# A change to a kernel

A Trainium2 kernel in raw Bass. Each change is traced through the code before it is run; then its result is given, and at the end why.

## The inputs

From the reference program:

~~~python
D_MODEL = 2048
BATCH = 1
SEQ = 256
DEPTH = 1
N_HEADS_ATTN = 8
HEAD_DIM = 128
N_IDX_HEADS = 16
IDX_DIM = 64
TOPK_MAX = 256
Q_BLOCK = 128
N_RET_HEADS = 8
RET_QK_DIM = 128
RET_V_DIM = 256
RET_CHUNK = 128
N_MEM = 256
N_MEM_HEADS = 4
MEM_HEAD_DIM = 256
D_FF = -(-8 * D_MODEL // (3 * 256)) * 256
ROPE_THETA = 10000.0
EPS = 1e-6
N_BRANCHES = 3
A_WIDTH = N_HEADS_ATTN * HEAD_DIM
IDX_Q_WIDTH = N_IDX_HEADS * IDX_DIM
RET_QK_WIDTH = N_RET_HEADS * RET_QK_DIM
RET_V_WIDTH = N_RET_HEADS * RET_V_DIM
MEM_WIDTH = N_MEM_HEADS * MEM_HEAD_DIM
COL_SIZES = (A_WIDTH, A_WIDTH, A_WIDTH, IDX_Q_WIDTH, IDX_DIM, N_IDX_HEADS,
             RET_QK_WIDTH, RET_QK_WIDTH, RET_V_WIDTH, RET_V_WIDTH, MEM_WIDTH, N_BRANCHES * D_MODEL)
COL_SPLITS = tuple(sum(COL_SIZES[:i + 1]) for i in range(len(COL_SIZES) - 1))
IN_COLS = sum(COL_SIZES)
DEPTH_2 = 2
N_A = DEPTH_2 // 2
N_B = DEPTH_2 - N_A
SSM_WIDTH = D_MODEL
SSM_GROUP = 16
SSM_GROUPS = SSM_WIDTH // SSM_GROUP
N_KV = 4
def setup_inputs(seed=0):
    out = dict(first_inputs(seed))
    for name, value in second_inputs(seed + 1).items():
        if name != "x":
            out[name + "_2"] = value
    return out
def setup_inputs(seed=0):
    import zlib
    import numpy as np
    out = dict(_drawn_inputs(seed))
    spreads = {}
    factors = {'g_mem': 6.442,
     'norm_g_2': 8.0,
     'mod_b_2': 8.0,
     'ssm_lam_re_2': 64.0,
     'ssm_lam_im_2': 3.712,
     'ssm_log_step_2': 4.01,
     'ssm_b_re_2': 5.117,
     'ssm_b_im_2': 4.981,
     'ssm_c_re_2': 5.218,
     'ssm_c_im_2': 5.082,
     'ssm_w_glu_2': 3.71,
     'ssm_b_glu_2': 8.0,
     'kv_norm_g_2': 8.0,
     'kv_mod_b_2': 8.0,
     'cmp_pe_2': 8.0,
     'cmp_w1_2': 2.725,
     'cmp_b1_2': 34.723,
     'cmp_b2_2': 64.0,
     'final_norm_g_2': 8.162}
    for name, (base, spread) in spreads.items():
        noise = np.random.default_rng([zlib.crc32(name.encode()), seed]).standard_normal(out[name].shape)
        drawn = base * np.exp(spread * noise) if base else spread * noise
        out[name] = __import__('jax').numpy.asarray(drawn.astype(out[name].dtype))
    for name, factor in factors.items():
        out[name] = (out[name] * factor).astype(out[name].dtype)
    return out
~~~

## The kernel

This version passes the check below. Parts that the changes do not touch are left out, as marked.

~~~python
from contextlib import ExitStack
import concourse.bass as bass
import numpy as np
from concourse import mybir
F32 = mybir.dt.float32
F32R = mybir.dt.float32r
I32 = mybir.dt.int32
ALU = mybir.AluOpType
ACT = mybir.ActivationFunctionType
AX = mybir.AxisListType.X
P = 128
S = 256
D = 2048
# ... lines 14 to 47 left out
def with_mods(units, pieces, clear):
    out, per = [], -(-len(units) // len(pieces))
    for n, piece in enumerate(pieces):
        part, done = units[n * per:(n + 1) * per], 0
# ... lines 52 to 59 left out
for _name, _units, _banks in PHASES:
    _list = [("unit", _name, _u) for _u in range(_units)]
    if _name == "ss":
        _list = [("unit", "su", 0)]
        for _u in range(1, _units // 2):
            _list += [("unit", "su", _u), ("unit", "sz", _u - 1)]
        _list += [("unit", "sz", _units // 2 - 1)]
# ... lines 67 to 105 left out
SSM_CHUNKS, PAIRS = D // P, 4
# ... lines 107 to 118 left out
S5_PAIRS = SSM_CHUNKS * PAIRS
# ... lines 120 to 131 left out
def spread(phase, tasks=()):
# ... lines 133 to 276 left out
class Steps:
    def __init__(self, eng, sem):
        self.eng, self.sem, self.n, self.i, self.stride = eng, sem, 0, None, 0
# ... lines 280 to 282 left out
    def wait(self):
        self.eng.wait_ge(self.sem, self.n if self.i is None else self.i * self.stride + self.n)
# ... lines 285 to 289 left out
def program(nc, A, out, x_kept):
    with ExitStack() as ctx:
        def sb(name, shape):
            return ctx.enter_context(nc.sbuf_tensor(name, shape, F32))
        def sem(name):
            return ctx.enter_context(nc.semaphore(name))
# ... lines 296 to 364 left out
        h3T, uT, zT = pair(0, 16), feats(48), pair(0, 64)
# ... lines 366 to 378 left out
        ssm_kept = nc.dram_tensor("ssm_kept", (SSM_CHUNKS, P, 1024), F32, kind="Internal").ap()
        a_wide = nc.dram_tensor("a_wide", (SSM_CHUNKS, P, 256), F32, kind="Internal").ap()
        frac_kept = nc.dram_tensor("frac_kept", (SSM_CHUNKS, P, 512), F32, kind="Internal").ap()
        turns_t, first_frac_t = (work[:, 5 + k, :].rearrange("p (q c) -> p q c", q=PAIRS) for k in range(2))
        frac_t, whole_t = (early[:, 512 * k:512 * k + 512].rearrange("p (q c) -> p q c", q=PAIRS) for k in range(2))
        ssm_u = [early[:, 1024 + 256 * b:1280 + 256 * b].rearrange("p (s c) -> p s c", s=2) for b in range(2)]
# ... lines 385 to 413 left out
        TMP = (4, 5, 6)
        def halves_of(ap):
            return ap.rearrange("p (t s) -> p t s", t=2)
        def both(x, j):
            return x[:, 2 * j:2 * j + 2, :].rearrange("p c t -> p (c t)")
        row, nsa_row = early[:, 0:D], area(8, D)
        def sums_of(piece):
            if piece < 2:
                return area(88, D)
            return early[:, 0:D] if piece < 7 else work[:, 0:4, :].rearrange("p b n -> p (b n)")
        pos_i = area(96, S).bitcast(I32)
        rope_pos, rope_ang, rope_k, rope_abs = area(97, S), [area(98, S), area(99, S)], area(100, S), area(101, S)
        s5_raw = area(102, 3 * 64).rearrange("p (k n) -> p k n", k=3)
        s5_dt, s5_thr, s5_sin, s5_sin2 = (area(103, 256)[:, 64 * k:64 * k + 64] for k in range(4))
        s5_tmp = [area(104, 320)[:, 64 * k:64 * k + 64] for k in range(5)]
        ret_stat = bn_all[:, :, :]
        def stream_bank(b):
            return psum[:, b % 4, :]
        def side_bank(n):
            return psum[:, 4 + n % 4, :]
        landed = [sem(f"ring_half{s}_landed") for s in range(2 * RING)]
        units_done, first_tile_done = sem("units_done"), sem("first_tile_done")
        hi_made = sem("hi_made")
        cut_done = sem("cut_done")
        rounded = sem("rounded")
        evacuated = [sem(f"stream_bank{b}_evacuated") for b in range(4)]
        side_done = sem("side_done")
        side_read = [sem(f"side_bank{b}_read") for b in range(4)]
        consts_landed, tables_landed, x_landed = sem("consts_landed"), sem("tables_landed"), sem("x_landed")
        mem_landed = [sem(f"mem_half{h}_landed") for h in range(2)]
        mem_factor = sem("mem_factor")
        decay_landed, rows_landed = sem("decay_landed"), sem("rows_landed")
        norm_squares, norm_mean, norm_root, norm_scaled = (sem("norm_" + n) for n in ("squares", "mean", "root", "scaled"))
        x1_factor = sem("x1_factor")
        roped, idx_added = sem("roped"), sem("idx_added")
        head_max, head_exp, head_prob = sem("head_max"), sem("head_exp"), sem("head_prob")
        ret_var, ret_root, ret_gated = sem("ret_var"), sem("ret_root"), sem("ret_gated")
        res_mean, res_root, res_added = sem("res_mean"), sem("res_root"), sem("res_added")
        act_ready, trig_done, s5_ready = sem("c_act_ready"), sem("trig_done"), sem("s5_ready")
        act_steps, dve_steps, pool_steps = sem("act_steps"), sem("dve_steps"), sem("pool_steps")
        ang_ready, rope_ready = sem("ang_ready"), sem("rope_ready")
# ... lines 455 to 461 stand in the diff
            sem("ssm_" + n) for n in ("fracs_kept", "first_frac", "frac_landed", "trig", "fall"))
        ssm_in_done, ssm_prod, ssm_back, ssm_direct, ssm_y = (
            sem("ssm_" + n) for n in ("in", "prod", "back", "direct", "y"))
        cmp_vblock, v_zero, o_added = sem("cmp_vblock"), sem("v_zero"), sem("o_added")
        out_ready, out_stored = sem("out_ready"), sem("out_stored")
        late_landed, y_hi, y_cut, hn_hi, hn_cut = (sem(n) for n in ("late_landed", "y_hi", "y_cut", "hn_hi", "hn_cut"))
        s5_raw_landed, x_again_landed, final_row_landed = sem("s5_raw_landed"), sem("x_again_landed"), sem("final_row_landed")
        consts_made, res_squares = sem("consts_made"), sem("res_squares")
        few_hi, few_cut = sem("few_hi"), sem("few_cut")
        wide_copied, rope_swapped, cin_made = (sem(n) for n in ("wide_copied", "rope_swapped", "cin_made"))
        ik_copied = sem("ik_copied")
        glu_gate, sel_ready, ssm_gelu, glu_cut = sem("glu_gate"), sem("sel_ready"), sem("ssm_gelu"), sem("glu_cut")
        pos_landed, s5_params, mix_part = sem("pos_landed"), sem("s5_params"), sem("mix_part")
        mem_factors, mem_factor_row = stat[:, 48:48 + TT], work[:, TMP[0], 0:S]
        mem_diagonal = work[:, TMP[1], 0:S].rearrange("p (t s) -> p t s", t=TT)
        p_cmp = work[:, TMP[0], 0:2 * P]
        few_w = {"ngate": (w_ng, 3 * NQ, area(16, 1024), area(20, 1024))}
        few = {"idx_w": early[:, 0:S], "ngate": work[:, TMP[2], 0:S]}
        def ik_parts(of, g, h):
            cols = of[:, g % RING, h * HALF:(h + 1) * HALF].rearrange("p (k n) -> p k n", n=P)
            return cols[:, :, 0:64], cols[:, :, 64:64 + N_IDX]
        def iw_half(h):
            return w_iw[:, h * KT // 2:(h + 1) * KT // 2, :]
        def written(n):
            return side_done, n + 1
        def read(n):
            return side_read[n % 4], n // 4 + 1
        def multiplied(phase, u):
            return units_done, 2 * POS[("unit", phase, u)] + 2
        def visited(step):
            if step[0] == "cmp_hidden":
                return [("unit", "cw", 2 * step[1] + half) for half in range(2)]
            return [step] if step[0] in ("unit", "mod") else []
        def emptied(b):
            of, count = EMPTIED[b]
            return evacuated[of], count
        def sides(phase, pair):
            b = (B0[phase] + 2 * pair) % 4
            return psum[:, b:b + 2, 0:S], psum[:, b:b + 2, S:2 * S]
        def two(ap):
            return ap.rearrange("p (c t) -> p c t", c=2)
# ... lines 503 to 510 left out
        def last_reads(uses):
            return [read(n) for n in uses[-4:]]
        NORM_TO = {"mem": (memT, vecs[:, V["g_mem"], :], None), "x": (hT, vecs[:, V["g_pre_mix"], :], None),
                   "x1": (h2T, vecs[:, V["g_pre_ffn"], :], None),
                   "x2": (h3T, gains[:, 0, :], modv[:, PIECES.index("s5_shift"), :]),
                   "x3": (hkvT, gains[:, 1, :], modv[:, PIECES.index("kv_shift"), :])}
        S_MAG2, S_TURN, S_ARE, S_AIM = 0, 1, 2, 3
        def sz_bank(cc):
            return B0["ss"] + 4 * cc + 1
# ... lines 520 to 569 left out
        def _(pe):
            def cut_half(phase, u, h, i=None, per=0):
                g = POS[("unit", phase, u)]
                value = 2 * g + h + 1
                pe.wait_ge(cut_done, value if i is None else i * (2 * per) + value)
# ... lines 575 to 577 left out
            def free_bank(b, i=None, uses=0):
# ... lines 579 to 599 left out
                step = low_part.offset - top_part.offset
                first = top_part if step > 0 else low_part
                assert top_part.tensor.name == low_part.tensor.name
                return bass.AP(tensor=top_part.tensor, offset=first.offset, ap=[first.ap[0], [abs(step), 2], first.ap[1]])
            def wide_unit(phase, u, x):
                b = B0[phase] + u
                for h in range(2):
                    slot = cut_half(phase, u, h)
                    if h == 0:
                        bank = free_bank(b)
                    for k in range(h * KT // 2, (h + 1) * KT // 2, 2):
                        for kk in (k, k + 1):
                            for w in operand[phase](kk) if u == 0 and phase in operand else []:
                                pe.wait_ge(*w)
                        wide, narrow = ([("wide", kk) for kk in (k, k + 1)], [("narrow", kk) for kk in (k, k + 1)])
                        for form, kk in (wide + narrow if k < KT - 2 else wide[:1] + narrow + wide[1:]):
                            cols = slice(kk * P, (kk + 1) * P)
                            if form == "wide":
                                mm = pe.matmul(bank, r32(hi[:, slot, cols]), both_parts(x, kk), start=(kk == 0),
                                               stop=(kk == KT - 1))
                            else:
                                mm = pe.matmul(bank[:, 0:S], r32(ring[:, slot, cols]), r32(x[0][:, kk, :]), start=False, stop=False)
                    release(mm, phase, u, h)
            def first_wide_pair(phase, x):
                for h in range(2):
                    slots = [cut_half(phase, u, h) for u in range(2)]
                    if h == 0:
                        banks = [free_bank(B0[phase] + u) for u in range(2)]
                    for k in range(h * KT // 2, (h + 1) * KT // 2):
                        if k % 2 == 0 and k // 2 + TURNS_BEFORE < KT // 2:
                            side(("norm", FIRST[phase], k // 2 + TURNS_BEFORE))
                        for w in operand[phase](k):
                            pe.wait_ge(*w)
                        cols = slice(k * P, (k + 1) * P)
                        for u in range(2):
                            both, narrow = ((hi, both_parts(x, k), banks[u]), (ring, r32(x[0][:, k, :]), banks[u][:, 0:S]))
                            order = (both, narrow) if k < KT - 1 else (narrow, both)
                            for n, (w, moving, bank) in enumerate(order):
                                mm = pe.matmul(bank, r32(w[:, slots[u], cols]), moving, start=(k == 0 and n == 0),
                                               stop=(k == KT - 1 and n == 1))
# ... lines 640 to 648 stand in the diff
                    for k in range(h * KT // 2, (h + 1) * KT // 2):
                        if u == 0 and phase in FIRST and k % 2 == 0 and k // 2 + TURNS_BEFORE < KT // 2:
                            side(("norm", FIRST[phase], k // 2 + TURNS_BEFORE))
                        for w in operand[phase](k) if u == 0 and phase in operand else []:
                            pe.wait_ge(*w)
                        m = 64 + N_IDX if phase == "ik" else P
                        cols = slice(k * P, k * P + m)
                        for n, (w, part) in enumerate(((hi, 0), (hi, 1), (ring, 0))):
                            mm = pe.matmul(bank[0:m, half:half + S], r32(w[:, slot, cols]), r32(x[part][:, k, :]),
                                           start=(k == 0 and n == 0), stop=(k == KT - 1 and n == 2))
                    release(mm, phase, u, h)
            def n_unit(phase, u, x, kg, groups, b, i=None, per=0, uses=0):
                if kg == 0:
                    free_bank(b, i, uses)
                    free_bank(b + 1, i, uses)
                for h in range(2):
                    slot = cut_half(phase, u, h, i, per)
                    for kk in range(h * KG // 2, (h + 1) * KG // 2):
                        for w in operand[phase](kg * KG + kk) if u == kg and phase in operand else []:
                            pe.wait_ge(*w)
                        for t in range(TT):
                            for n, (part, w) in enumerate(((0, hi), (0, ring), (1, hi))):
                                cols = w[:, slot, kk * CHUNK:(kk + 1) * CHUNK]
                                if phase in ("ff0", "ff1"):
                                    cols = w[:, slot, h * HALF:(h + 1) * HALF].rearrange("p (a k n) -> p k a n", a=4, k=2)[:, kk % 2]
                                mm = pe.matmul(stream_bank(b + t), r32(x[part][:, kg * KG + kk, t * P:(t + 1) * P]),
                                               r32(cols), start=(kg == 0 and kk == 0 and n == 0),
                                               stop=(kg == groups - 1 and kk == KG - 1 and n == 2))
                    release(mm, phase, u, h)
            def first_pair(phase, x, b):
                turns = {(0, 1, 1): NORM_X1[2:4], (1, 0, 0): NORM_X1[4:6], (1, 1, 0): NORM_X1[6:]}
                for t in range(TT):
                    bank = free_bank(b + t)
                    for u in range(2):
                        for h in range(2):
                            for turn in turns.get((t, u, h), []):
                                side(turn)
                            slot = cut_half(phase, u, h)
                            if h == 0:
                                pe.wait_ge(*x1_turned(t, u))
                            halves_of_tiles = [w[:, slot, h * HALF:(h + 1) * HALF].rearrange("p (a k n) -> p k a n", a=4, k=2)
# ... lines 690 to 722 left out
            T_RHS = {"mk": memT, "mq": hT, "ik": hT, "iq": hT, "aq": hT, "ak": hT, "rq": hT, "rk": hT,
                     "su": h3T, "sz": h3T, "glu": yT, "kvt": hkvT, "nq": hnT}
# ... lines 725 to 750 left out
            def plain_unit(phase, u):
# ... lines 752 to 758 left out
                elif phase in T_RHS:
                    t_unit(phase, u, T_RHS[phase])
# ... lines 761 to 1025 left out
            def inputs(cc):
                pe.wait_ge(ssm_u_ready, cc + 1)
                pe.wait_ge(*kept_landed(cc))
                if cc:
                    pe.wait_ge(ssm_prod, cc)
                else:
                    for w in last_reads([SIDE[s] for s in BEFORE_S5]):
                        pe.wait_ge(*w)
                for part in range(2):
                    for s, b in enumerate((ssm_b(cc, 0), ssm_b(cc, 1))):
                        for q in range(PAIRS):
                            rows = slice(32 * q, 32 * q + 32)
                            mm = pe.matmul(psum[:, 4 + q, part * HS:(part + 1) * HS], b[rows, part, :],
                                           ssm_u[cc % 2][rows, s, :], start=(s == 0), stop=(s == 1))
                mm.then_inc(ssm_in_done, 1)
            def direct_terms(cc):
                bank = free_bank(direct_bank(cc))
                pe.wait_ge(turned_landed[cc % 2], 16 * (cc // 2 + 1))
                for m in range(2):
                    for q in range(PAIRS):
                        rows = slice(32 * q, 32 * q + 32)
                        mm = pe.matmul(bank[rows, 32 * m:32 * m + 32], b_turned[cc % 2][:, m, rows], ssm_w(cc)[:, m, q, :],
                                       start=True, stop=True)
                mm.then_inc(ssm_direct, 1)
            def outputs(cc):
                bank = free_bank(y_bank(cc))
                pe.wait_ge(ssm_back, cc + 1)
                for k in range(2):
                    for q in range(PAIRS):
                        pe.matmul(bank[32 * q:32 * q + 32, HS:2 * HS], ssm_w(cc)[:, k, q, :], back_q[0][:, q, k, :],
                                  start=(k == 0), stop=(k == 1))
                pe.wait_ge(*emptied(direct_bank(cc)))
                for q in range(PAIRS):
                    rows = slice(32 * q, 32 * q + 32)
                    pe.matmul(bank[rows, 0:HS], direct[rows, :], ssm_u[cc % 2][rows, 0, :], start=True, stop=False)
                for k in range(2):
                    for q in range(PAIRS):
                        mm = pe.matmul(bank[32 * q:32 * q + 32, 1:HS], ssm_w(cc)[:, 2 + k, q, :],
                                       back_q[0][:, q, k, 0:HS - 1], start=False, stop=(k == 1))
                mm.then_inc(ssm_y, 1)
            steps(BEFORE_S5)
            t_unit("su", 0, h3T, own_bank=su_bank(0))
            inputs(0)
            direct_terms(0)
# ... lines 1070 to 1079 stand in the diff
            steps(NSA_OUT)
        @block.scalar
        def _(act):
            did = Steps(act, act_steps)
            for h in range(2):
                cols = slice(h * (D // 2), (h + 1) * (D // 2))
                for t in range(TT):
                    act.dma_start(mem_in[:, t, cols], A["mem"][t * P:(t + 1) * P, cols]).then_inc(mem_landed[h], 16)
            act.dma_start(cst[:, 128:896], A["cst"][:, 128:896]).then_inc(tables_landed, 16)
            act.dma_start(early[:, 0:512], A["early"]).then_inc(tables_landed, 16)
            def load_root_table():
                did(act.activation(stat[:, 44:45], ones[:, 0:1], ACT.Sqrt))
                did.wait()
            def root(n_norm, t):
                act.wait_ge(norm_mean, TT * n_norm + t + 1)
                act.activation(stat[:, 2 + t:3 + t], stat[:, 2 + t:3 + t], ACT.Sqrt).then_inc(norm_root, 1)
            def squares(tag, src, junk):
                for t in range(TT):
                    if t:
                        act.wait_ge(norm_squares, SQUARES[tag] - 1)
                    act.activation(junk, src[:, t, :], ACT.Square, accum_out=stat[:, 32 + 4 * t:33 + 4 * t]).then_inc(norm_squares, 1)
                for t in range(TT):
                    root(NORMS[tag], t)
            def square_of_sum(tag, t, c, k):
                parts = NORM_PARTS[tag]
                k += 1 - TT * parts
                act.wait_ge(res_added, RES_ADDED[tag] + k)
                act.wait_ge(norm_squares, SQUARES[tag] + k - 1)
                act.activation(xn[:, 1, D - D // parts:D], xr[:, t, c * D // parts:(c + 1) * D // parts], ACT.Square,
                               accum_out=stat[:, 32 + 4 * t + c:33 + 4 * t + c]).then_inc(norm_squares, 1)
            def squares_of_sum(tag, c):
                for t in range(TT):
                    square_of_sum(tag, t, c, TT * c + t)
                    if c == NORM_PARTS[tag] - 1:
                        root(NORMS[tag], t)
            def first_branch():
                ahead = POS[("unit", "wo", 15)] + LEAD
                cut(ahead, halves_=(0,))
                last_of_wo(0)
                branch_root(0, 0)
                cut(ahead, halves_=(1,))
# ... lines 1121 to 1189 left out
            T_DST = {"mq": mqT, "su": uT, "sz": zT[1], "nq": qT}
            N_DST = {"mv": mv, "av": av, "rv": rv}
            def cut(g, i=None, per=0, halves_=(0, 1)):
                if g >= UNITS or PLAN[g][0] == "mod" or PLAN[g][1] == "cw":
                    return
                for h in halves_:
                    value = 16 * (g // RING + 1)
                    act.wait_ge(landed[(2 * g + h) % (2 * RING)], value if i is None else i * (per // RING * 16) + value)
                    if g >= RING:
                        value = 2 * (g - RING) + h + 1
                        act.wait_ge(units_done, value if i is None else i * (2 * per) + value)
# ... lines 1201 to 1250 left out
            def unit(phase, u):
# ... lines 1252 to 1264 left out
                elif phase in T_DST and u % 2:
                    act.wait_ge(*multiplied(phase, u))
                    copy_bank(phase, u // 2, both(T_DST[phase], u // 2), ACT.Silu if phase == "sz" else ACT.Copy)
# ... lines 1268 to 1353 left out
            def side(step):
                kind, n = step[0], SIDE[step]
                done = side_read[n % 4]
                if kind == "norm":
# ... lines 1358 to 1370 left out
                    for c in range(2):
                        k = 2 * j + c
                        part = side_bank(n)[:, c * S:(c + 1) * S]
                        if shift is None:
# ... lines 1375 to 1459 left out
                    for x in visited(step):
                        cut(POS[x] + LEAD)
                    if step[0] == "unit":
                        unit(step[1], step[2])
                    elif step[0] in LOCAL:
                        if step[0] != "mod":
                            local(step)
                    else:
                        side(step)
            def branch_root(n, t):
                act.wait_ge(res_mean, TT * n + t + 1)
                act.activation(stat[:, 40 + t:41 + t], stat[:, 40 + t:41 + t], ACT.Sqrt).then_inc(res_root, 1)
            act.wait_ge(consts_made, CONSTS_MADE)
            act.wait_ge(consts_landed, 32)
            act.activation(c_act[:, :], vecs[:, V["c"], :], ACT.Silu).then_inc(act_ready, 1)
            load_root_table()
            cut(0, halves_=(0,))
            steps(MIXER[:KT // 4])
            act.dma_start(x_in, A["x"].rearrange("(t p) n -> p t n", p=P)).then_inc(x_landed, 16)
            act.dma_start(pos_i, A["positions"].broadcast_to([P, S])).then_inc(pos_landed, 16)
            act.dma_start(s5_raw, A["s5_raw"]).then_inc(s5_raw_landed, 16)
            cut(0, halves_=(1,))
            steps(MIXER[KT // 4:KT // 2])
            cut(1)
            act.wait_ge(tables_landed, 32)
            steps(MIXER[KT // 2:])
            steps(MIX)
            act.wait_ge(*written(SIDE[("mod_turn", MIX_PIECE + 1)]))
            act.dma_start(xr, A["x"].rearrange("(t p) n -> p t n", p=P)).then_inc(x_again_landed, 16)
            act.dma_start(row, A["g_post_mix"].broadcast_to([P, D])).then_inc(rows_landed, 16)
            act.wait_ge(raw_kept, 16 * SSM_CHUNKS)
            steps(OUT[:-1])
            first_branch()
            for part in FFN[:3]:
                steps(part)
            def load(cc):
                act.dma_start(kept(cc), ssm_kept[cc]).then_inc(ssm_landed[cc % 3], 16)
            def load_turned(cc):
                act.dma_start(b_turned[cc % 2], A["ssm_bt"][cc].rearrange("p (a n) -> p a n", a=2)).then_inc(turned_landed[cc % 2], 16)
            def load_fracs(cc):
                act.dma_start(whole_t, frac_kept[cc].rearrange("p (q c) -> p q c", q=PAIRS)).then_inc(ssm_frac, 16)
            def sines(cc):
                if cc:
                    act.wait_ge(ssm_trig, cc)
                    act.wait_ge(ssm_frac, 16 * cc)
                else:
                    act.wait_ge(first_frac, 1)
                source = whole_t if cc else first_frac_t
                did(act.activation(frac_t, source, ACT.Abs))
                did(act.activation(sin_t[cc % 2], source, ACT.Sin, scale=TURN_F))
                did.wait()
            def cosines(cc):
                did(act.activation(cos_t[cc % 2][:, :, 0, :], frac_t, ACT.Sin, scale=-TURN_F, bias=half_pi[:, 0:1]))
                act.activation(cos_t[cc % 2][:, :, 1, :], frac_t, ACT.Sin, scale=TURN_F,
# ... lines 1514 to 1520 stand in the diff
                last = cc == SSM_CHUNKS - 1
                b = su_bank(cc)
                act.wait_ge(*multiplied("su", cc))
                if cc >= 2:
                    act.wait_ge(*emptied(y_bank(cc - 2)))
                act.activation(ssm_u[cc % 2], by_parity(stream_bank(b)[:, 0:S]), ACT.Copy).then_inc(ssm_u_ready, 1)
                act.wait_ge(ssm_u_ready, cc + 1)
                act.nop().then_inc(evacuated[b % 4], 2 if last else 1)
            def direct_lows(cc):
                act.wait_ge(ssm_direct, cc + 1)
                if cc:
                    act.wait_ge(*emptied(direct_bank(cc - 1)))
                act.activation(direct_low, stream_bank(direct_bank(cc))[:, 32:64], ACT.Copy, scale=-1.0).then_inc(ssm_low, 1)
            def gelus(first, end):
                act.wait_ge(*emptied(y_bank(end - 1)))
                part = uT[:, first:end, :].rearrange("p c t -> p (c t)")
                act.activation(part, part, ACT.Gelu_apprx_tanh).then_inc(ssm_gelu, 1)
            act.wait_ge(fracs_kept, 16 * (SSM_CHUNKS - 1))
            load(0)
            steps(FFN[3])
            branch_and_sum(1, "x2", last_of_fo1)
            for j, step in enumerate(BEFORE_S5):
                steps([step])
                if j == 1:
                    load_turned(0)
                    load_fracs(1)
                elif j == 3:
                    load(1)
                    load_turned(1)
            sines(0)
            inputs_turned(0)
            cosines(0)
            cut(POS[("unit", "su", 0)] + LEAD)
            load(2)
            keep_gate(0)
            falls(0)
            for cc in range(SSM_CHUNKS):
                if cc + 1 < SSM_CHUNKS:
                    cut(POS[("unit", "su", cc + 1)] + LEAD)
                    if 1 <= cc and cc + 2 < SSM_CHUNKS:
                        act.wait_ge(ssm_y, cc)
                        load(cc + 2)
                direct_lows(cc)
                if cc + 2 < SSM_CHUNKS:
                    load_turned(cc + 2)
                if cc + 1 < SSM_CHUNKS:
                    sines(cc + 1)
                    cosines(cc + 1)
                    inputs_turned(cc + 1)
                cut(POS[("unit", "sz", cc)] + LEAD)
# ... lines 1571 to 1581 stand in the diff
            act.wait_ge(ssm_gelu, len(GELU_AT) - 1)
            for q in range(4):
                if q == 3:
                    gelus(*GELU_AT[SSM_CHUNKS - 1])
                    act.wait_ge(ssm_gelu, len(GELU_AT))
                act.activation(r32(yT[0][:, 4 * q:4 * q + 4, :]), uT[:, 4 * q:4 * q + 4, :], ACT.Copy).then_inc(y_hi, 1)
            load_gate(0)
            steps(S5_GLU + S5_OUT)
            act.dma_start(early[:, 0:LATE], A["late"]).then_inc(late_landed, 16)
            steps(NSA)
            load_gate(1)
            act.dma_start(final_row, A["final_norm_g"].broadcast_to([P, D])).then_inc(final_row_landed, 16)
            steps(NSA_OUT)
        @block.vector
        def _(dve):
            did = Steps(dve, dve_steps)
            def then(ins):
                did(ins)
                did.wait()
            def rms_scale(tag, t):
                n_norm, parts = NORMS[tag], NORM_PARTS[tag]
                by_tile = parts if tag in ("x1", "x2") else 1
                dve.wait_ge(norm_squares, SQUARES[tag] - (TT - 1 - t) * by_tile)
                then(dve.tensor_reduce(stat[:, t:t + 1], stat[:, 32 + 4 * t:32 + 4 * t + parts], AX, ALU.add))
                dve.tensor_scalar(stat[:, 2 + t:3 + t], stat[:, t:t + 1], 1.0 / D, EPS, ALU.mult, ALU.add).then_inc(norm_mean, 1)
                dve.wait_ge(norm_root, TT * n_norm + t + 1)
                then(dve.reciprocal(stat[:, 4 + t:5 + t], stat[:, 2 + t:3 + t]))
            def rms(tag, src, dst, t):
                rms_scale(tag, t)
                for c in range(D // CHUNK):
                    cols = slice(c * CHUNK, (c + 1) * CHUNK)
                    dve.tensor_scalar(dst[:, t, cols], src[:, t, cols], stat[:, 4 + t:5 + t], None,
                                      ALU.mult).then_inc(norm_scaled, 1)
            def angles():
                dve.wait_ge(pos_landed, 16)
                then(dve.tensor_copy(rope_pos, pos_i))
                for w in range(2):
                    r, k = rope_ang[w], rope_k
                    then(dve.tensor_scalar(r, rope_pos, freq[:, w:w + 1], None, ALU.mult))
                    then(dve.tensor_scalar(k, r, 1.0 / TURN, ROUND, ALU.mult, ALU.add))
                    then(dve.tensor_scalar(k, k, -ROUND, None, ALU.add))
# ... lines 1623 to 1626 left out
            def s5_states():
# ... lines 1628 to 1684 left out
                dve.nop().then_inc(s5_params, 1)
# ... lines 1686 to 1758 left out
            def local(step):
                if step[0] == "x1_root":
                    for t in range(TT):
                        rms_scale("x1", t)
                        dve.nop().then_inc(x1_factor, 1)
# ... lines 1764 to 1797 left out
            def side(step):
                kind, n = step[0], SIDE[step]
                done = side_read[n % 4]
                if kind == "norm":
# ... lines 1802 to 1813 left out
                    if shift is None:
# ... lines 1815 to 2075 left out
            def cut(g, i=None, per=0, per_hi=0, halves_=(0, 1)):
                if g >= UNITS:
                    return
                if PLAN[g][1] == "cw":
                    dve.wait_ge(cut_done, 2 * g)
                    dve.nop().then_inc(cut_done, 2)
                    return
                for h in halves_:
                    cols = slice(h * HALF, (h + 1) * HALF)
                    slot = ring[:, g % RING, cols]
                    if PLAN[g][0] == "unit":
                        value = 2 * HI[g] - 1 + h
                        dve.wait_ge(hi_made, value if i is None else i * (2 * per_hi) + value)
# ... lines 2089 to 2098 left out
                    dve.wait_ge(landed[(2 * g + h) % (2 * RING)], value if i is None else i * (per // RING * 16) + value)
                    if k == 0 and piece in SUMS_BEFORE:
                        dve.wait_ge(*written(SIDE[("mod_turn", SUMS_BEFORE[piece])]))
                    dve.wait_ge(cut_done, 2 * g if i is None else i * (2 * per) + 2 * g)
# ... lines 2103 to 2204 left out
            def direct_block(cc):
                dve.wait_ge(ssm_low, cc + 1)
                dve.tensor_tensor(direct, stream_bank(direct_bank(cc))[:, 0:32], direct_low,
                                  ALU.add).then_inc(evacuated[direct_bank(cc) % 4], 2 if cc == SSM_CHUNKS - 1 else 1)
            def products(cc):
                dve.wait_ge(ssm_in_done, cc + 1)
                dve.wait_ge(ssm_trig, cc + 1)
                if cc:
                    dve.wait_ge(ssm_back, cc)
                drive = psum[:, 4:8, 0:S].rearrange("p q (a c) -> p q a c", a=2)
                did(dve.tensor_tensor(rot[0], drive, cos_t[cc % 2], ALU.mult))
                dve.tensor_tensor(rot[1], drive, sin_t[cc % 2].unsqueeze(2).broadcast_to([P, PAIRS, 2, HS]),
                                  ALU.mult).then_inc(ssm_prod, 1)
            def skip(cc):
                b = y_bank(cc)
                dve.wait_ge(ssm_y, cc + 1)
                ins = dve.scalar_tensor_tensor(out=by_parity(uT[:, cc, :]), in0=ssm_u[cc % 2],
                                               scalar=vecs[:, V["d_skip"], cc:cc + 1],
                                               in1=stream_bank(b)[:, 0:S].rearrange("p (s c) -> p s c", s=2),
                                               op0=ALU.mult, op1=ALU.add)
                ins.then_inc(evacuated[b % 4], 1)
            def rotated(cc):
                re, im = rot[0][:, :, 0, :], rot[0][:, :, 1, :]
                did(dve.tensor_tensor(re, re, rot[1][:, :, 1, :], ALU.subtract))
                did(dve.tensor_tensor(im, rot[1][:, :, 0, :], im, ALU.subtract))
            def scan(cc):
                dve.wait_ge(ssm_fall, cc + 1)
                for part in range(2):
                    z = rot_parts[:, part, :]
                    did(dve.tensor_tensor_scan(z, fall.rearrange("p q c -> p (q c)"), z, 0.0, ALU.mult, ALU.add))
            def back(cc):
                did(dve.tensor_tensor(back_q[0], rot[0], cos_t[cc % 2], ALU.mult))
                did(dve.tensor_tensor(back_q[1], rot[0], sin_t[cc % 2].unsqueeze(2).broadcast_to([P, PAIRS, 2, HS]),
                                      ALU.mult))
            def back_sums():
                for part in range(2):
                    x = back_q[0][:, :, part, :]
                    ins = dve.tensor_tensor(x, x, back_q[1][:, :, 1 - part, :], ALU.add)
                    if part == 0:
                        did(ins)
                return ins
            did(dve.memset(fall[:, :, 0:1], 0.0))
            steps(BEFORE_S5)
            dve.nop().then_inc(evacuated[y_bank(-1) % 4], 1)
            cut(POS[("unit", "su", 0)] + LEAD)
            modulation(1, "kv_norm", "kv_scale", 0)
            modulation(2, "norm1", "nsa_scale", 1)
# ... lines 2252 to 2259 stand in the diff
                    cut(POS[("unit", "su", cc + 1)] + LEAD, halves_=(0,))
                did.wait()
                scan(cc)
# ... lines 2263 to 2268 stand in the diff
                did.wait()
                back_sums().then_inc(ssm_back, 1)
                cut(POS[("unit", "sz", cc)] + LEAD, halves_=(1,))
            skip(SSM_CHUNKS - 1)
            for q in range(4):
                dve.wait_ge(y_hi, q + 1)
                dve.tensor_tensor(r32(yT[1][:, 4 * q:4 * q + 4, :]), uT[:, 4 * q:4 * q + 4, :], as32(yT[0][:, 4 * q:4 * q + 4, :]),
                                  ALU.subtract).then_inc(y_cut, 1)
            steps(S5_GLU + S5_OUT)
            for t in range(TT):
                add_gated("so", 3, t)
                rms("x3", xr, xn, t)
            steps(NSA)
            steps(NSA_OUT)
            for t in range(TT):
                add_gated("no", 3, t)
                rms_scale("out", t)
                for half in range(2):
                    z = y_out[:, t, half * (D // 2):(half + 1) * (D // 2)]
                    dve.tensor_scalar(z, z, stat[:, 4 + t:5 + t], None, ALU.mult).then_inc(out_ready, 1)
        @block.gpsimd
        def _(pool):
            did = Steps(pool, pool_steps)
            pool.memset(ones[:, :], 1.0).then_inc(consts_made, 1)
            pool.memset(half_pi[:, :], float(np.pi / 2)).then_inc(consts_made, 1)
            pool.memset(round_up[:, :], ROUND).then_inc(consts_made, 1)
            pool.memset(minus_half_pi[:, :], -float(np.pi / 2)).then_inc(consts_made, 1)
            did(pool.memset(turn_sign, 1.0))
            did.wait()
            for which, start, end in ((0, 0, 64), (1, 0, 32), (1, 64, 96)):
                did(pool.memset(turn_sign[start:end, which:which + 1], -1.0))
                did.wait()
            pool.nop().then_inc(consts_made, 1)
            pool.wait_ge(s5_params, 1)
            pool.wait_ge(a_kept, 16)
            pool.wait_ge(ret_gated, TT * 4)
            for cc in range(SSM_CHUNKS):
                if cc:
                    pool.wait_ge(raw_kept, 16 * cc)
                for q in range(PAIRS):
                    rows, cols = slice(32 * q, 32 * q + 32), slice(256 * q, 256 * q + 256)
# ... lines 2310 to 2332 left out
            for n, cc in enumerate([*range(1, SSM_CHUNKS), 0]):
# ... lines 2334 to 2357 left out
def kernel(**inputs):
    import concourse.bacc as bacc
    from concourse.bass_utils import run_bass_kernel_spmd
    x = {n: np.asarray(a) for n, a in inputs.items()}
# ... lines 2362 to 2384 left out
    phases = {
# ... lines 2386 to 2391 left out
        "su": t_units(s_in[:, :D]), "sz": t_units(s_in[:, D:]), "glu": t_units(x["ssm_w_glu_2"][0]),
# ... lines 2393 to 2436 left out
    bc = np.zeros((SSM_CHUNKS + 1, P, SSM_COLS), f)
    bmat = bc[:SSM_CHUNKS, :, :SSM_B].reshape(SSM_CHUNKS, PAIRS, 2, 16, PAIRS, 2, 2, 64)
    cmat = np.zeros((SSM_CHUNKS, 2, 64, 2, PAIRS, 2, 16), f)
    for part, name in enumerate(("ssm_b_re_2", "ssm_b_im_2")):
        b = x[name][0].reshape(SSM_CHUNKS, PAIRS, 2, 64, 16)
# ... lines 2442 to 2444 left out
    bc[:SSM_CHUNKS, :, :SSM_B] = bmat.reshape(SSM_CHUNKS, P, SSM_B)
    bt = np.stack([bc[:SSM_CHUNKS, :, :SSM_B].reshape(SSM_CHUNKS, PAIRS, 32, PAIRS, 2, P)[:, q, :, q] for q in range(PAIRS)], 1)
    bt = bt.transpose(0, 4, 3, 1, 2).reshape(SSM_CHUNKS, P, 2 * P)
    for part, name in enumerate(("ssm_c_re_2", "ssm_c_im_2")):
        c = x[name][0].reshape(SSM_CHUNKS, PAIRS, 2, 16, 64)
        for g in range(2):
            cmat[:, g, :, part, :, g, :] = c[:, :, g].transpose(0, 3, 1, 2)
    bc[:SSM_CHUNKS, :, SSM_B:] = cmat.reshape(SSM_CHUNKS, P, SSM_C)
# ... lines 2453 to 2466 left out
~~~

## The check

Each version is built for the chip and then run in the instruction-level simulator with its race detector on. The run must end, and the outputs must be finite and agree with the reference within bounds. A version can fail by a data race, a semaphore race, a deadlock, NaN or inf, wrong values, a read of memory that it has not written, or a refusal by the build. The simulator fills memory that was never written with NaN and refuses most reads of bytes that still belong to an earlier tile. The race detector takes semaphore waits and drains, with what follows from them, as order. Queue order serves between TensorE's matmuls and transposes, except in the row-tile case below; on another engine it does not order a compute instruction's write after an earlier compute instruction's read, whatever the distance. It also counts as data races, when nothing orders them, two engines on one PSUM bank and 32-partition quadrant, reads included; two matmuls from different row tiles of one tiling mode into one bank and quadrant; and two Pool instructions in which different Q7 cores both read or both write the same 16 partitions, the cores being counted from each operand's start partition. A wait on an engine's compute instruction covers its earlier compute instructions. Most reads of SBUF or PSUM bytes last written under another tensor's name are refused, padding included.

## Change 1, to the kernel above

~~~diff
--- before.py
+++ after.py
@@ -455,7 +455,7 @@
         hn_whole = sem("hn_whole")
         mod_gain, gate_kept, gate_landed = sem("mod_gain"), sem("gate_kept"), sem("gate_landed")
         ssm_landed = [sem(f"ssm_in{b}_landed") for b in range(3)]
-        ssm_u_ready, ssm_low = sem("ssm_u"), sem("ssm_low")
+        ssm_u_ready, ssm_low, ssm_scanned = sem("ssm_u"), sem("ssm_low"), sem("ssm_scanned")
         a_kept, raw_landed, raw_kept = sem("ssm_a_kept"), sem("ssm_raw_landed"), sem("ssm_raw_kept")
         turned_landed = [sem(f"ssm_turned{b}_landed") for b in range(2)]
         fracs_kept, first_frac, ssm_frac, ssm_trig, ssm_fall = (
@@ -640,9 +640,12 @@
                             if u == 0 and k % (KT // 2) == KT // 2 - 1:
                                 release(mm, phase, 0, h)
                 mm.then_inc(units_done, 2 * RUN[("unit", phase, 1)])
-            def t_unit(phase, u, x, i=None, per=0, uses=0, own_bank=None):
+            def t_unit(phase, u, x, i=None, per=0, uses=0, own_bank=None, between_halves=None):
                 b, half = (B0[phase] + u // 2, (u % 2) * S) if own_bank is None else (own_bank, 0)
                 for h in range(2):
+                    if h == 1 and between_halves is not None:
+                        inputs(between_halves)
+                        direct_terms(between_halves)
                     slot = cut_half(phase, u, h, i, per)
                     if h == 0:
                         bank = free_bank(b, i, uses) if half == 0 else stream_bank(b)
@@ -1070,10 +1073,10 @@
             for cc in range(SSM_CHUNKS):
                 if cc + 1 < SSM_CHUNKS:
                     t_unit("su", cc + 1, h3T, own_bank=su_bank(cc + 1))
-                t_unit("sz", cc, h3T, own_bank=sz_bank(cc))
-                if cc + 1 < SSM_CHUNKS:
+                if cc == SSM_CHUNKS - 2:
                     inputs(cc + 1)
                     direct_terms(cc + 1)
+                t_unit("sz", cc, h3T, own_bank=sz_bank(cc), between_halves=cc + 1 if cc < SSM_CHUNKS - 2 else None)
                 outputs(cc)
             steps(S5_GLU + S5_OUT)
             steps(NSA)
@@ -1514,7 +1517,7 @@
                                bias=minus_half_pi[:, 0:1]).then_inc(ssm_trig, 1)
             def falls(cc):
                 if cc:
-                    act.wait_ge(ssm_back, cc)
+                    act.wait_ge(ssm_scanned, cc)
                 col = s5[:, S_MAG2, PAIRS * cc:PAIRS * cc + PAIRS].unsqueeze(2).broadcast_to([P, PAIRS, HS - 1])
                 act.activation(fall[:, :, 1:HS], col, ACT.Copy).then_inc(ssm_fall, 1)
             def inputs_turned(cc):
@@ -1571,11 +1574,11 @@
                 if cc + 2 < SSM_CHUNKS:
                     act.wait_ge(ssm_trig, cc + 2)
                     load_fracs(cc + 2)
+                if cc + 1 < SSM_CHUNKS:
+                    falls(cc + 1)
                 act.wait_ge(*multiplied("sz", cc))
                 act.activation(zT[1][:, cc, :], stream_bank(sz_bank(cc))[:, 0:S],
                                ACT.Silu).then_inc(evacuated[sz_bank(cc) % 4], 2 if cc == SSM_CHUNKS - 1 else 1)
-                if cc + 1 < SSM_CHUNKS:
-                    falls(cc + 1)
                 if cc in GELU_AT and cc < SSM_CHUNKS - 1:
                     gelus(*GELU_AT[cc])
             act.wait_ge(ssm_y, SSM_CHUNKS)
@@ -2252,8 +2255,6 @@
             for cc in range(SSM_CHUNKS):
                 later = cc + 1 < SSM_CHUNKS
                 products(cc)
-                if cc:
-                    skip(cc - 1)
                 dve.wait_ge(ssm_prod, cc + 1)
                 rotated(cc)
                 if later:
@@ -2263,6 +2264,9 @@
                 if later:
                     cut(POS[("unit", "su", cc + 1)] + LEAD, halves_=(1,))
                 did.wait()
+                dve.nop().then_inc(ssm_scanned, 1)
+                if cc:
+                    skip(cc - 1)
                 direct_block(cc)
                 back(cc)
                 cut(POS[("unit", "sz", cc)] + LEAD, halves_=(0,))
~~~

### Trace

1. The diff, in order.
   - A semaphore `ssm_scanned` is added.
   - `t_unit` gains `between_halves`. At `h == 1` it issues `inputs` and `direct_terms` for that chunk (banks 4 to 7 and the direct bank).
   - The PE loop drops `inputs(cc + 1)` and `direct_terms(cc + 1)` after `sz`. For cc 0 to 13 they go between the halves of `sz(cc)`, and for cc = 14 before `sz(14)`.
   - `falls(cc)` waits on `ssm_scanned` instead of `ssm_back`, and its call moves ahead of `act.wait_ge(*multiplied("sz", cc))`.
   - On the Vector queue `skip(cc - 1)` moves from after `products(cc)` to after the scan. A nop incrementing `ssm_scanned` follows `did.wait()`.

2. Definitions and counts. SSM_CHUNKS = D // P = 16. `inputs` and `direct_terms` are defined before the first SSM unit is called, and earlier calls have `between_halves=None`, so no name is missing. Chunk 0 is issued before the loop, cc 0 to 13 issue chunks 1 to 14, cc = 14 issues 15, and cc = 15 issues none. Each chunk is issued once and in order, so `ssm_in_done` and `ssm_direct` still reach 16.

3. Does interleaving disturb the open sz group? `inputs` writes `psum[:, 4 + q, ...]`, while `t_unit` writes `stream_bank(sz_bank)`, one of banks 0 to 3. `direct_terms` takes a bank through its own `free_bank`. The Trainium skill's PSUM page says `first_mm` clears bits over one 2 KiB bank and the written quadrants, so a start flag in another bank leaves the sz sum alone. The `bank_of` style lines for su, direct and y are left out. `evacuated` is incremented by 2 at the last chunk for su, sz and direct, while y has the early nop plus 16, which gives 17 each and fits one fixed bank per role. The first half's `release` sits on its own matmul before the inserted work.

4. Can PE block between the halves? At cc = 5, `inputs(6)` waits `ssm_u_ready` 7, kept chunk 6, and `ssm_prod` 6. `inputs_turned(6)` on ScalarE needs su(6), already multiplied, and `emptied(y_bank(4))`, which is `skip(4)` in Vector trip 5. That skip needs `ssm_y` 5 from `outputs(4)` and `scan(5)`, which needs `falls(5)` from ScalarE trip 4. None of these needs the second half of sz(5). `direct_terms(6)` needs `direct_block(5)`, which needs `direct_lows(5)`, earlier on the ScalarE queue than `inputs_turned(6)`. No cycle is seen here.

5. Is `fall` safe? `scan(cc)` reads it through `did`, then `did.wait()`, then the nop. The nop comes after a wait on completion, so `ssm_scanned` = cc + 1 means both scans are complete. `falls(cc + 1)` waits exactly that value. The race on `fall` itself is closed.

6. Does the later `skip` leave buffers exposed? `skip(cc - 1)` still precedes `direct_block(cc)` and `back(cc)` on the Vector queue, and carries `dve.wait_ge(ssm_y, cc)`. So `direct` and `back_q`, read by `outputs(cc - 1)`, are not overwritten early. `ssm_u[cc % 2]` is rewritten only after `emptied(y_bank(cc - 2))`. The gelus wait for `emptied(y_bank(end - 1))`. If an entry for a trip up to 13 had end = cc + 1, Vector trip cc + 1 would first need a cut made in ScalarE trip cc + 1, a cycle. `GELU_AT` is left out, so this stays open and is not counted as found.

7. Which other ScalarE writes relied on the old wait `act.wait_ge(ssm_back, cc)` in `falls(cc)`? `sines(cc + 1)` and `cosines(cc + 1)` write `sin_t` and `cos_t` at index (cc + 1) % 2. The last reader of that index is `back(cc - 1)`, by `dve.tensor_tensor(back_q[0], rot[0], cos_t[cc % 2], ...)` and its sine twin. Formerly `falls(cc)` in ScalarE trip cc - 1 waited `ssm_back` = cc, which covers `back(cc - 1)`. Now it waits only for the scan, before `back(cc - 1)`.

8. Does another wait restore that order? By trips:
   - cc = 0 writes index 1 for the first time.
   - cc = 1 has `act.wait_ge(ssm_y, 1)` before `load(3)`. `outputs(0)` waited `ssm_back` 1, so `back(0)` is covered.
   - cc = 7 waits `ssm_y` 7, which covers `back(6)`.
   - cc = 13 waits `ssm_y` 13, since 15 < 16, which covers `back(12)`.
   - cc = 14 has `cc + 2 < SSM_CHUNKS` as 16 < 16, false. No `ssm_y` wait is issued, yet `cc + 1 < SSM_CHUNKS` holds, so `sines(15)` and `cosines(15)` run. They write index 1, read by `back(13)`.

9. The ScalarE waits ahead of `sines(15)`, tested for coverage of `back(13)`:
   - `falls(14)`: `ssm_scanned` 14, signalled before `skip(12)`, `direct_block(13)` and `back(13)`.
   - `multiplied("sz", 13)`: PE finishes it before `outputs(13)`, the first PE step to wait `ssm_back` 14.
   - `direct_lows(14)`: `ssm_direct` 15 comes from between the halves of sz(13), also before `outputs(13)`. `emptied(direct_bank(13))` is `direct_block(13)`, issued just before `back(13)`, and does not cover it.
   - `inputs_turned(14)`: `emptied(y_bank(12))` is `skip(12)`, before `back(13)`.
   - `sines(15)`: `ssm_trig` 15 is ScalarE's own, and `ssm_frac` is a load issued after `ssm_trig` in trip 13.
   - `cut(POS su(15) + LEAD)`: waits on the unit RING places earlier. Only if that were su(15) itself would `outputs(13)` be covered. LEAD and RING are left out. The opening cuts 0 and 1 suggest LEAD = 2, and a prefetching ring normally has more slots than its lead.
   - A gelu in trip 13 would help only with end = 14.

   So the printed lines leave the write of `sin_t[1]` and `cos_t[1]` unordered with the Vector reads.

10. Is it also close in time? Once `direct_block(13)` completes, PE still has the second half of `sz(13)` to run before ScalarE reaches the short `direct_lows(14)` and then the sine, while the Vector engine starts the two `back(13)` products. Both streams are on separate engines, and the Trainium skill's architecture page says such engines synchronize only through semaphores. The detector needs only the missing order.

11. Weighing. Step 9's fault follows from the removed `ssm_back` wait and the guard on the last load, and hits one trip whatever the timing. The gelu cycle of step 6 depends on an unseen table and ranks below. The forecast is a data race on the sine and cosine tables between `back(13)` and `sines(15)` or `cosines(15)`.

Verdict before the run: it fails with a data race (chance of passing: 17 in 100).

### Result

The version failed with a data race.

~~~text
RaceCondition: Single-core race (core 0)
WRITE(arena_high) without proper synchronization with prior op READ(arena_high) which is DVE instruction #1801, but this WRITE is only synchronized with DVE instructions through #1799.
Prior Instruction I-27350 : DVE TensorTensor out=[dt.float32@arena_high_set+9216:[[16384, 128], [1, 1024]]] in=[dt.float32@work_set:[[3584, 128], [128, 4], [512, 2], [1, 128]], dt.float32@arena_high_set+12800:[[16384, 128], [128, 4], [0, 2], [1, 128]]] op=AluOpType.mult  update:S[dve_steps]++1
Current Instruction I-22252 : ACT Activation out=[dt.float32@arena_high_set+12800:[[16384, 128], [1, 512]]] in=[dt.float32@early_set+512:[[2560, 128], [1, 512]], 0, 6.283185, 0] func=ActivationFunctionType.Sin  update:S[act_steps]++1
~~~

## Trying a fix

Steps 7 to 9 already found this fault. DVE #1801 is the sine product of `back(13)`, reading `sin_t` at `arena_high_set+12800`; the ACT `Sin` is `sines(15)`, ordered only through #1799, `direct_block(13)`. A repair must order both table writes after `back(cc - 2)`, so the wait belongs inside `sines`.

~~~diff
--- before.py
+++ after.py
@@ -1503,4 +1503,6 @@
                 act.dma_start(whole_t, frac_kept[cc].rearrange("p (q c) -> p q c", q=PAIRS)).then_inc(ssm_frac, 16)
             def sines(cc):
+                if cc > 1:
+                    act.wait_ge(ssm_back, cc - 1)
                 if cc:
                     act.wait_ge(ssm_trig, cc)
~~~

`ssm_back` at 14 follows both products of `back(13)`, so the wait closes the write of `sin_t` and, in queue order, of `cos_t` by `cosines(15)`. For chunks 2 to 14 the existing `ssm_y` wait already implies it. No cycle is seen: `back(13)` needs `falls(13)`, `direct_lows(13)` and cuts issued in ScalarE trips before 14. The remaining risk is a hidden fault in the last two trips or in the left-out `GELU_AT`, which ranks low. Chance of passing: 86 in 100.

The patched version passed the check.

The run confirms that ordering the table writes after `back(cc - 2)` removes the race and that nothing else fails; the patched version was not run on a chip. The patch cures the fault. For chunks 2 to 14 the wait repeats order already there. For chunk 15 it holds the `ACT.Abs` and both table writes until `ssm_back` reaches 14, which comes after `back(13)`, the half cut behind it and the sums of `back_sums`; `falls` keeps `ssm_scanned`. The wait need not stand inside `sines`: a wait for `ssm_back` at `cc` in the loop just before `sines(cc + 1)` would also serve (not run).

## Why change 1 failed

The deciding rule, that engines synchronize only through semaphores, is in the Trainium skill's architecture page. Before the change `act.wait_ge(ssm_back, cc)` in `falls` ordered more than the write of `fall`: it also kept the next table writes behind the earlier `back`. A chip is exposed too: the write could reach the table before or during the read (not run).

The trace in hindsight. The trace's forecast was right. Step 7 decided it by asking what else the removed `ssm_back` wait had protected, and steps 8 and 9 found the one trip where `ssm_y` does not replace it. Step 10 leaves out the `ACT.Abs` that runs before the sine.

Step 3 rested on left-out bank helpers, step 6 on `GELU_AT`, and step 9 on a guess about LEAD and RING. The race shows that no cut closed the gap. The patched version keeps the early gelus and the moved `skip`, has one wait more and passes, so the cycle of step 6 does not occur in it.

To carry over. When a wait is weakened to an earlier event, list every later read or write that relied on it, on that engine or on one that it signals, not just the buffer beside it. Then check the last trips, where a loop guard may drop the other wait that covers the rest.
